# A change to a kernel

A Trainium2 kernel in raw Bass. Each change is traced through the code before it is run; then its result is given, and at the end why.

## The inputs

From the reference program:

~~~python
D_MODEL = 1024
BATCH = 1
SEQ = 128
DEPTH = 4
DEC_BATCH = 1
DEC_SEQ = 512
PAST_LEN = 128
GRID_W = 64
N_MIXERS = 3
N_HEADS = 16
N_KV_HEADS = 4
HEAD_DIM = D_MODEL // N_HEADS
Q_PER_KV = N_HEADS // N_KV_HEADS
QKV_DIM = (N_HEADS + 2 * N_KV_HEADS) * HEAD_DIM
WINDOW = 128
BLOCK = 128
ROPE_THETA = 10000.0
POOL_WINDOWS = (2, 4, 8, 16)
N_POOL_GROUPS = 4
POOL_GROUP_DIM = D_MODEL // N_POOL_GROUPS
N_FFT_GROUPS = 4
FFT_GROUP_DIM = D_MODEL // N_FFT_GROUPS
D_FF = ((8 * D_MODEL // 3 + 127) // 128) * 128
CONV_W = 3
EPS = 1e-6
NEG_INF = -1e30
N_ATTN_LAYERS = (DEPTH + 2) // 3
N_POOL_LAYERS = (DEPTH + 1) // 3
N_FFT_LAYERS = DEPTH // 3
kernel_name = 'hybrid_diffusion_prefix_trunk_step'
_drawn_inputs = setup_inputs
def setup_inputs(seed: int = 0) -> dict:
    key = jax.random.key(seed)
    ks = jax.random.split(key, 24)
    def nrm(k, shape, scale=1.0):
        return jax.random.normal(k, shape, jnp.float32) * scale
    cache_shape = (DEC_BATCH, N_ATTN_LAYERS, PAST_LEN, N_KV_HEADS, HEAD_DIM)
    return {
        'x_prompt': nrm(ks[0], (BATCH, SEQ, D_MODEL)),
        'x_sample': nrm(ks[1], (DEC_BATCH, DEC_SEQ, D_MODEL)),
        'cache_k': nrm(ks[2], cache_shape),
        'cache_v': nrm(ks[3], cache_shape),
        'c': nrm(ks[4], (DEC_BATCH, D_MODEL)),
        'c_ctx': nrm(ks[5], (D_MODEL,)),
        'norm_mix': 1.0 + nrm(ks[6], (DEPTH, D_MODEL), 0.1),
        'norm_ffn': 1.0 + nrm(ks[7], (DEPTH, D_MODEL), 0.1),
        'ada_w': nrm(ks[8], (DEPTH, D_MODEL, 6 * D_MODEL), 0.5 * D_MODEL ** -0.5),
        'ada_b': nrm(ks[9], (DEPTH, 6 * D_MODEL), 0.02),
        'attn_w_qkv': nrm(ks[10], (N_ATTN_LAYERS, D_MODEL, QKV_DIM), D_MODEL ** -0.5),
        'attn_q_norm': 1.0 + nrm(ks[11], (N_ATTN_LAYERS, HEAD_DIM), 0.1),
        'attn_k_norm': 1.0 + nrm(ks[12], (N_ATTN_LAYERS, HEAD_DIM), 0.1),
        'attn_sink': nrm(ks[13], (N_ATTN_LAYERS, N_HEADS)),
        'attn_w_o': nrm(ks[14], (N_ATTN_LAYERS, N_HEADS * HEAD_DIM, D_MODEL), (N_HEADS * HEAD_DIM) ** -0.5),
        'pool_w': nrm(ks[15], (N_POOL_LAYERS, N_POOL_GROUPS, POOL_GROUP_DIM, POOL_GROUP_DIM), POOL_GROUP_DIM ** -0.5),
        'pool_scale': 1.0 + nrm(ks[16], (N_POOL_LAYERS, D_MODEL), 0.1),
        'fnet_w': nrm(ks[17], (N_FFT_LAYERS, D_MODEL, D_MODEL), D_MODEL ** -0.5),
        'ffn_w_in': nrm(ks[18], (DEPTH, D_MODEL, 2 * D_FF), D_MODEL ** -0.5),
        'ffn_conv_w': nrm(ks[19], (DEPTH, CONV_W, 2 * D_FF), CONV_W ** -0.5),
        'ffn_conv_b': nrm(ks[20], (DEPTH, 2 * D_FF), 0.02),
        'ffn_w_out': nrm(ks[21], (DEPTH, D_FF, D_MODEL), D_FF ** -0.5),
    }
def setup_inputs(seed=0):
    import zlib
    import numpy as np
    out = dict(_drawn_inputs(seed))
    spreads = {}
    factors = {'cache_k': 3.174, 'attn_q_norm': 8.0, 'attn_sink': 8.0, 'ffn_conv_b': 5.079}
    for name, (base, spread) in spreads.items():
        noise = np.random.default_rng([zlib.crc32(name.encode()), seed]).standard_normal(out[name].shape)
        drawn = base * np.exp(spread * noise) if base else spread * noise
        out[name] = __import__('jax').numpy.asarray(drawn.astype(out[name].dtype))
    for name, factor in factors.items():
        out[name] = (out[name] * factor).astype(out[name].dtype)
    return out
~~~

## The kernel

This version passes the check below. Parts that the changes do not touch are left out, as marked.

~~~python
from contextlib import ExitStack
import numpy as np
import concourse.bass as bass
from concourse import mybir
F32 = mybir.dt.float32
F32R = mybir.dt.float32r
ALU = mybir.AluOpType
ACT = mybir.ActivationFunctionType
P = 128
D = 1024
KT = D // P
LAT, CTX = 512, 128
LAT0, CTX0 = 1, 514
NT = 644
NH = NT // 2
DEPTH = 4
KINDS = ("attn", "pool", "fnet", "attn")
HD = 64
NHEADS = 16
FF = 2816
FT = FF // P
HALF = FT // 2
AW = 256
NCH = 6 * D // AW
CT = AW // P
EPS = 1e-6
NEG = -1e30
WINDOWS = (2, 4, 8, 16)
REACH = 8
POOL_SPAN = [(max(P * b - REACH, 0), min(P * (b + 1) + REACH, LAT)) for b in range(LAT // P)]
POOL_AT = (0, P + REACH, P + REACH, 2 * P + 3 * REACH, 3 * P + 4 * REACH)
POOL_COLS = 4 * P + 4 * REACH
MIX_UNITS = {"attn": 20, "pool": 0, "fnet": 8}
FFN_UNITS = 2 * (2 * HALF + KT)
FIRST_CHUNKS = 2 * D // AW
# ... lines 36 to 39 left out
STREAMS = ((LAT0, LAT, 0), (CTX0, CTX, 1))
class Chain:
    def __init__(self, eng, sem):
        self.eng, self.sem, self.n, self.off = eng, sem, 0, 0
    def link(self, ins):
        self.n += 1
        ins.then_inc(self.sem, 1)
        self.eng.wait_ge(self.sem, self.n + self.off)
    def enter(self, i, per):
        self.off, self.start, self.per = i * per, self.n, per
    def leave(self, iterations):
        assert self.n - self.start == self.per
        self.off, self.n = 0, self.start + self.per * iterations
def build(nc, t):
    with ExitStack() as ctx:
        def sb(name, shape, dt=F32, stack=None):
            return (stack or ctx).enter_context(nc.sbuf_tensor(name, shape, dt))
        def sem(name):
            return ctx.enter_context(nc.semaphore(name))
# ... lines 59 to 64 left out
        ada_w = [sb(f"ada_w{s}", [P, KT, AW]) for s in range(2)]
# ... lines 66 to 74 left out
        conv = sb("conv", [P, DEPTH * 2 * FT, 4])
# ... lines 76 to 79 left out
        two_heads = sb("two_heads", [P, 2])
        ident = sb("ident", [P, P])
        pick = sb("pick", [P, 2])
# ... lines 83 to 98 left out
        tmp_store = sb("tmp_store", [P, 6 * (NT + 12)])
        with ExitStack() as a:
            f_hi = sb("f_hi", [P, HALF, NT], F32R, a)
            f_lo = sb("f_lo", [P, HALF, NT], F32R, a)
        with ExitStack() as a:
            qkv = sb("qkv", [P, 12, NT], F32, a)
            v_tok = sb("v_tok", [P, 5, 256], F32, a)
# ... lines 106 to 113 left out
            stat = sb("stat", [P, 2, 2, 8], F32, a)
        with ExitStack() as a:
            z = [sb(f"z{s}", [P, 5 * P], F32, a) for s in range(2)]
            h_whole = sb("h_whole", [P, KT, NT], F32, a)
            sb("unused_pool", [P, 2 * HALF * NT + 16 - 10 * P - KT * NT], F32, a)
            pool_tab = sb("pool_tab", [P, 4, POOL_COLS], F32, a)
        with ExitStack() as a:
            tab_hi = sb("tab_hi", [P, 10, 512], F32R, a)
            tab_lo = sb("tab_lo", [P, 10, 512], F32R, a)
            ctx_tab = sb("ctx_tab", [P, 256], F32, a)
            sb("unused_fnet", [P, 768], F32, a)
            with ExitStack() as b:
                ab_hi = sb("ab_hi", [P, 4, 512], F32R, b)
                ab_lo = sb("ab_lo", [P, 4, 512], F32R, b)
                ab_ctx = sb("ab_ctx", [P, 512], F32, b)
            tab_raw = sb("tab_raw", [P, 10, 512], F32, a)
        stage_store = sb("stage_store", [P, 64 * 256 + 64])
        assert stage_store is not None and tmp_store is not None
        ps = ctx.enter_context(nc.psum_tensor("ps", [P, 8, 512], F32))
        INV_LAT, INV_CTX, ADA_ROWS, ADA_COLS = 4, 5, 6, 7
        SUMS = slice(256, 266)
        Q0, K0, V0 = 4, 2, 0
        const_in = sem("const_in")
        x_in = sem("x_in")
        stage_in = sem("stage_in")
        raw_in = [sem(f"raw_in{s}") for s in range(2)]
# ... lines 140 to 154 left out
        u_padded = sem("u_padded")
        conv_init = sem("conv_init")
        rms_made = sem("rms_made")
        rstd_made = sem("rstd_made")
        xn_made = sem("xn_made")
        hh_made = sem("hh_made")
        hl_made = sem("hl_made")
        cond_made = sem("cond_made")
        ada_in = [sem(f"ada_in{s}") for s in range(2)]
        ada_mm = sem("ada_mm")
        ada_row = sem("ada_row")
        ada_col = sem("ada_col")
        ada_done = sem("ada_done")
        conv_done = sem("conv_done")
        silu_made = sem("silu_made")
        prod_made = sem("prod_made")
        fl_made = sem("fl_made")
        qk_ready = sem("qk_ready")
        v_turned = sem("v_turned")
# ... lines 174 to 198 left out
        def wait_taken(eng, u):
            eng.wait_ge(taken[u % 2], u // 2 + 1)
        def sq_base(layer, second):
            return SQ0[layer] + (KT + (10 if KINDS[layer] == "attn" else 0) if second else 0)
        def low_base(layer, second):
            return KT * (2 * layer + second - (layer > 1 or (layer == 1 and second)))
        def rms_base(layer, second):
            return RMS0[layer] + (1 + (10 if KINDS[layer] == "attn" else 0) if second else 0)
        def last_update(layer, second, kk):
            return UNIT0[layer] + (MIX_UNITS[KINDS[layer]] if second else 0) - KT + kk
        def explicit(layer, second):
            return KINDS[layer] in ("pool", "fnet") and not second
        def halves(ap):
            return ap.rearrange("p (a b) -> p a b", a=2)
        def z_product(s):
            return ps[:].rearrange("p b n -> p (b n)")[:, (4 + 2 * s) * 512:(4 + 2 * s) * 512 + 5 * P]
        def product(s):
            return ps[:, 2 * s:2 * s + 2, 0:NH]
        units = []
        for layer, kind in enumerate(KINDS):
            if kind == "attn":
                a = layer // 3
                units += [(KT, t["w_qkv"], 12 * a + n) for n in range(12)]
                units += [(KT, t["w_o"], KT * a + n) for n in range(KT)]
            elif kind == "fnet":
                units += [(KT, t["w_fnet"], n) for n in range(KT)]
            for half in range(2):
                units += [(KT, t["w_in"], (2 * layer + half) * 2 * HALF + n) for n in range(2 * HALF)]
                units += [(HALF, t["w_out"], (2 * layer + half) * KT + n) for n in range(KT)]
        assert len(units) == UNIT0[DEPTH]
        CONSTS = ((cond, "cond"), (ada_bias, "ada_bias"), (gains, "gains"), (pool_scale, "pool_scale"),
                  (pick, "pick"), (two_heads, "two_heads"), (ident, "ident"), (conv, "conv"),
                  (head_gain, "head_gain"), (sink, "sink"))
        JOINED = ((LAT0, CTX0 - LAT0, 0), (CTX0, CTX, 1))
        PADS = ((0, LAT0), (LAT0 + LAT, 1), (CTX0 + CTX, NT - CTX0 - CTX))
        N_SETUP = 5 + 2 * len(PADS)
        STAGE_IN = (5, 5, 5, 10)
        TOKEN_BLOCKS = [LAT0 + P * n for n in range(LAT // P)] + [CTX0]
        KEYS = ((128, 384), (0, 384), (0, 384), (0, 256), (128, 256))
        BLOCKS = ((1, 2, 3), (0, 1, 2, 3), (0, 1, 2, 3), (0, 1, 3), (1,))
        WORK = [(nb, tile) for nb in range(5) for tile in range(KT)]
        block = ctx.enter_context(nc.Block())
        @block.sync
        def _(sp):
            def load_unit(u, par, k, src):
                if not isinstance(u, int) or u >= 2:
                    sp.wait_ge(lo_made, u - 1)
                sp.dma_start(w_raw[par][:, 0:k, :], src).then_inc(raw_in[par], 16)
            def load_units(u0, n):
                for u in range(u0, u0 + n):
                    k, arr, row = units[u]
                    load_unit(u, u % 2, k, arr[row].rearrange("p (k c) -> p k c", k=k))
            def load_chunk(c, par, src):
                if not isinstance(c, int) or c >= 2:
                    sp.wait_ge(ada_mm, c - 1)
                sp.dma_start(ada_w[par][:], src).then_inc(ada_in[par], 16)
            def chunk_rows(c):
                return t["ada_w"][c].rearrange("p (k c) -> p k c", k=KT)
            def looped(arr, k, row):
                return arr[bass.ds(row, 1)].rearrange("a p (k c) -> p (a k) c", k=k)
            for dst, src in CONSTS:
                sp.dma_start(dst[:], t[src]).then_inc(const_in, 16)
            load_units(0, 2)
            for c in range(2):
                load_chunk(c, c, chunk_rows(c))
            sp.dma_start(x[:], t["x"]).then_inc(x_in, 16)
            for c in range(2, FIRST_CHUNKS):
                load_chunk(c, c % 2, chunk_rows(c))
            for layer, kind in enumerate(KINDS):
                u0 = UNIT0[layer]
                if layer and kind != "pool":
                    load_units(u0, 2)
                    sp.wait_ge(unit_done, u0)
                a = layer // 3
                if kind == "attn":
                    for dst, src in ((rope_cos[:], t["rope_cos"]), (rope_sin[:], t["rope_sin"]),
                                     (band[:], t["band"]), (ck[:], t["cache_k"][a]), (cv[:], t["cache_v"][a])):
                        sp.dma_start(dst, src).then_inc(stage_in, 16)
                elif kind == "fnet":
                    sp.dma_start(tab_raw[:, 0:6, :], t["dft"][4:10].rearrange("k p c -> p k c")).then_inc(tab_in[1], 16)
                    sp.dma_start(ctx_tab[:], t["dft_ctx"]).then_inc(ctx_tab_in, 16)
                for n in range(MIX_UNITS[kind]):
                    if n >= 2:
                        load_units(u0 + n, 1)
                    if layer == 0 and FIRST_CHUNKS + n < NCH:
                        load_chunk(FIRST_CHUNKS + n, n % 2, chunk_rows(FIRST_CHUNKS + n))
                if kind == "attn":
                    sp.wait_ge(qk_ready, 10 * (a + 1))
                    sp.wait_ge(qkv_out, 12 * (a + 1))
                    sp.dma_start(t["new_k"][a], qkv[:, K0:K0 + 2, CTX0:CTX0 + CTX]).then_inc(out_sent, 16)
                    sp.dma_start(t["new_v"][a], qkv[:, V0:V0 + 2, CTX0:CTX0 + CTX]).then_inc(out_sent, 16)
                if layer + 1 < DEPTH and KINDS[layer + 1] == "pool":
                    sp.wait_ge(o_done, 40 * (a + 1))
                    sp.dma_start(pool_tab[:], t["pool_tab"]).then_inc(pool_in, 16)
                for half in range(2):
                    ub = u0 + MIX_UNITS[kind] + half * (2 * HALF + KT)
                    up_row = (2 * layer + half) * 2 * HALF
                    if half and layer + 1 < DEPTH and KINDS[layer + 1] == "fnet":
                        sp.wait_ge(pool_done, KT)
                        sp.dma_start(tab_raw[:, 6:10, :],
                                     t["dft"][0:4].rearrange("k p c -> p k c")).then_inc(tab_in[0], 16)
                    c0 = NCH * (layer + 1) + half * NCH // 2
                    with sp.Fori(0, HALF // 2) as i:
                        for n in range(4):
                            load_unit(i * 4 + (ub + n), n % 2, KT, looped(t["w_in"], KT, i * 4 + (up_row + n)))
                            if n % 2 and layer + 1 < DEPTH:
                                if kind == "pool":
                                    sp.wait_ge(pool_done, KT)
                                c = i * 2 + (c0 + n // 2)
                                load_chunk(c, n // 2, looped(t["ada_w"], KT, c))
# ... lines 309 to 316 left out
                    if half and layer + 1 < DEPTH and KINDS[layer + 1] == "pool":
                        sp.wait_ge(ada_mm, NCH * (layer + 2))
                        sp.dma_start(ada_w[0][:], t["w_pool"]).then_inc(w_pool_in, 16)
            for o in range(KT):
                wait_taken(sp, UNIT0[DEPTH] - KT + o)
                sp.dma_start(t["y"][:, o, :], x[:, o, :]).then_inc(out_sent, 16)
            sp.wait_ge(out_sent, 16 * (4 + KT))
        @block.gpsimd
        def _(pool):
# ... lines 326 to 345 left out
        def _(pe):
            def unit(u, par, k, rhs, ready=None, prior=None, middle=None):
                pe.wait_ge(lo_made, u + 1)
                if prior is None or not isinstance(prior, int) or prior > 0:
                    pe.wait_ge(taken[par], prior)
                for kk in range(k):
                    if middle and kk == k // 2:
                        middle()
                    if ready:
                        ready(kk)
                    b_hi, b_lo = rhs(kk)
                    for n, (w, b) in enumerate(((w_hi, b_hi), (w_hi, b_lo), (w_lo, b_hi))):
                        for hf in range(2):
                            mm = pe.matmul(ps[:, 2 * par + hf, 0:NH], w[par][:, kk, :],
                                           b[:, hf * NH:(hf + 1) * NH],
                                           start=(kk == 0 and n == 0), stop=(kk == k - 1 and n == 2))
                mm.then_inc(unit_done, 1)
            def h_tiles(kk):
                return h_hi[:, kk, :], h_lo[:, kk, :]
            def f_tiles(kk):
                return f_hi[:, kk, :], f_lo[:, kk, :]
# ... lines 367 to 390 left out
            def block_sums(src, sel, cols):
                for tb in range(5):
                    at = TOKEN_BLOCKS[tb]
                    c0 = SUMS.start + 2 * tb
                    mm = pe.matmul(ps[:, INV_CTX, c0:c0 + cols], src[:, at:at + P], sel, start=True, stop=True)
                return mm
            def turn_back(r):
                pe.wait_ge(inv_made, r + 1)
                for tb in range(5):
                    out = ps[:, INV_LAT, tb * P:(tb + 1) * P] if tb < 4 else ps[:, INV_CTX, 0:P]
                    mm = pe.transpose(out, inv_wide[:, tb, :], ident[:])
                mm.then_inc(inv_turned, 1)
            def sum_squares(layer, second):
                m = 2 * layer + second
                pe.wait_ge(sq_added, (KT - 1) * (m + 1))
                if m:
                    pe.wait_ge(rstd_made, m)
                if second and KINDS[layer] == "attn":
                    pe.wait_ge(ol_made, 40 * (layer // 3 + 1))
                block_sums(sq_sum, ones[:], 1).then_inc(sum_done, 1)
            def sum_heads(layer, i):
                a = layer // 3
                pe.wait_ge(sq_made, SQ0[layer] + KT + i + 1)
                pe.wait_ge(rstd_made, 2 * layer + 1)
                if i:
                    pe.wait_ge(qk_normed, 10 * a + i)
                block_sums(sq[i % 2], two_heads[:], 2).then_inc(heads_summed, 1)
            def turn_heads(layer, i):
                turn_back(RMS0[layer] + 1 + i)
            def ada_multiply(c, par, turn):
                pe.wait_ge(ada_in[par], turn * 16 + 16)
                if not isinstance(c, int) or c >= 1:
                    pe.wait_ge(ada_row, c)
                for r in range(2):
                    for j in range(4):
                        mm = pe.matmul(ps[32 * j:32 * j + 32, ADA_ROWS, 0:AW], cond_act[:, 4 * r + j, :],
                                       ada_w[par][:, 4 * r + j, :], start=(r == 0), stop=(r == 1),
                                       skip_group_check=True)
                mm.then_inc(ada_mm, 1)
            def ada_turn(c):
                pe.wait_ge(ada_row, c + 1)
                if not isinstance(c, int) or c >= 1:
                    pe.wait_ge(ada_done, c)
                for n in range(CT):
                    mm = pe.matmul(ps[:, ADA_COLS, 2 * n:2 * n + 2], ada_rows[:, n * P:(n + 1) * P], pick[:],
                                   start=True, stop=True)
                mm.then_inc(ada_col, 1)
            pe.wait_ge(const_in, 16 * len(CONSTS))
            pe.wait_ge(setup_done, N_SETUP)
            pe.wait_ge(cond_made, 1)
            for c in range(FIRST_CHUNKS):
                ada_multiply(c, c % 2, c // 2)
                if c:
                    ada_turn(c - 1)
            ada_turn(FIRST_CHUNKS - 1)
            for layer, kind in enumerate(KINDS):
                u0 = UNIT0[layer]
                def first_layers_chunk(n):
                    c = FIRST_CHUNKS + n
                    if layer == 0 and c < NCH:
                        ada_multiply(c, c % 2, c // 2)
                    if layer == 0 and n and c - 1 < NCH:
                        ada_turn(c - 1)
                if explicit(layer, False):
                    sum_squares(layer, False)
                    turn_back(rms_base(layer, False))
                if kind == "attn":
                    a = layer // 3
                    unit_pair(u0, layer, False)
                    first_layers_chunk(0)
# ... lines 461 to 467 left out
                    if layer == 0:
                        ada_turn(FIRST_CHUNKS + 11)
                        pe.wait_ge(ada_done, FIRST_CHUNKS + 12)
                    sum_heads(layer, 9)
                    for v in range(2):
                        if v or a:
                            pe.wait_ge(v_ready, 2 * a + v)
                        for tb in range(5):
                            at = TOKEN_BLOCKS[tb]
                            mm = pe.transpose(ps[:, 6 + tb // 4, (tb % 4) * P:(tb % 4 + 1) * P],
                                              qkv[:, V0 + v, at:at + P], ident[:])
                        mm.then_inc(v_turned, 1)
                        if v == 0:
# ... lines 481 to 484 left out
                    def scores(w):
# ... lines 486 to 490 left out
                        for hd in range(2):
# ... lines 492 to 500 left out
                            mm.then_inc(s_done, 1)
                    def turn(w):
                        nb, _ = WORK[w - w0]
                        for hd in range(2):
                            pe.wait_ge(p_ready, 2 * w + hd + 1)
                            if w == w0:
                                pe.wait_ge(qk_normed, 10 * (a + 1))
                            if w - w0 >= 1:
                                pe.wait_ge(pt_made, 2 * (w - 1) + hd + 1)
                            for b in BLOCKS[nb]:
                                mm = pe.transpose(ps[:, 4 + hd, b * P:(b + 1) * P],
                                                  prob[w % 2][hd][:, b * P:(b + 1) * P], ident[:])
                            mm.then_inc(t_done, 1)
                    def values(w):
# ... lines 515 to 527 left out
                    for w in range(w0, w0 + 42):
                        if w < w0 + 40:
                            scores(w)
                        if w - w0 >= 2:
                            values(w - 2)
                        if 1 <= w - w0 <= 40:
                            turn(w - 1)
                    pe.wait_ge(ol_made, 40 * (a + 1))
                    for n in range(12, 20):
                        unit(u0 + n, n % 2, KT, h_tiles, None, (u0 + n) // 2)
                        if layer == 0 and FIRST_CHUNKS + n < NCH:
                            ada_multiply(FIRST_CHUNKS + n, n % 2, (FIRST_CHUNKS + n) // 2)
                        if layer == 0 and 12 < n <= NCH - FIRST_CHUNKS:
                            ada_turn(FIRST_CHUNKS + n - 1)
                elif kind == "pool":
                    def group_product(n):
                        par, g = n % 2, n // 2
                        pe.wait_ge(w_pool_in, 16)
                        pe.wait_ge(hh_made, KT * 2 * layer + 2 * g + 2)
                        pe.wait_ge(rstd_made, 2 * layer + 1)
                        if n >= 2:
                            pe.wait_ge(z_made, n - 1)
                        for tb in range(5):
                            at = TOKEN_BLOCKS[tb]
                            for kk in range(2):
                                mm = pe.matmul(ps[:, 4 + 2 * par + tb // 4, (tb % 4) * P:(tb % 4 + 1) * P],
                                               h_whole[:, 2 * g + kk, at:at + P], ada_w[0][:, n, kk * P:(kk + 1) * P],
                                               start=(kk == 0), stop=(kk == 1))
                        mm.then_inc(z_done, 1)
# ... lines 557 to 622 left out
                for half in range(2):
                    ub = u0 + MIX_UNITS[kind] + half * (2 * HALF + KT)
                    c0 = NCH * (layer + 1) + half * NCH // 2
                    fl0 = (2 * layer + half) * HALF
                    if half == 0:
                        unit_pair(ub, layer, True)
                    else:
                        unit(ub, 0, KT, h_tiles, None, ub // 2)
                        unit(ub + 1, 1, KT, h_tiles, None, ub // 2)
                    if not last:
                        ada_multiply(c0, 0, c0 // 2)
                    with pe.Fori(0, HALF // 2) as i:
                        for n in range(4):
                            u = ub + 2 + n
                            unit(i * 4 + u, n % 2, KT, h_tiles, None, i * 2 + u // 2)
                            if not last:
                                c = c0 + n // 2
                                if n % 2 == 0:
                                    ada_turn(i * 2 + c)
                                else:
                                    ada_multiply(i * 2 + (c + 1), (c + 1) % 2, i + (c + 1) // 2)
                    if not last:
                        ada_turn(c0 + HALF - 1)
                        ada_multiply(c0 + HALF, (c0 + HALF) % 2, (c0 + HALF) // 2)
                    def gated(kk):
                        pe.wait_ge(fl_made, fl0 + kk + 2)
                    unit(ub + 2 * HALF, 0, HALF, f_tiles, gated, (ub + 2 * HALF) // 2)
                    if not last:
                        ada_turn(c0 + HALF)
                    unit(ub + 2 * HALF + 1, 1, HALF, f_tiles, None, (ub + 2 * HALF) // 2)
                    with pe.Fori(0, KT // 2 - 1) as i:
                        for n in range(2):
                            u = i * 2 + (ub + 2 * HALF + 2 + n)
                            unit(u, n, HALF, f_tiles, None, i + (ub + 2 * HALF + 2) // 2)
        @block.scalar
        def _(act):
            def split_hi(u, par, k, turn):
                if not isinstance(u, int) or u >= 2:
                    act.wait_ge(unit_done, u - 1)
                act.wait_ge(raw_in[par], turn * 16 + 16)
                act.activation(w_hi[par][:, 0:k, :], w_raw[par][:, 0:k, :], ACT.Copy).then_inc(hi_made, 1)
            def split_next(u):
                if u + 2 < len(units):
                    split_hi(u + 2, u % 2, units[u + 2][0], (u + 2) // 2)
            def square_free(layer, second, kk):
                m = 2 * layer + second
                if kk == 0:
                    if m:
                        act.wait_ge(sum_done, m)
                elif kk >= 3:
                    act.wait_ge(sq_added, (KT - 1) * m + kk - 2)
                elif m:
                    act.wait_ge(sq_added, (KT - 1) * m)
                    if second and KINDS[layer] == "attn":
                        act.wait_ge(heads_summed, 10 * (layer // 3 + 1))
            def square(kk, src):
                dst = sq_sum if kk == 0 else sq[kk % 2]
                act.activation(dst[:], src, ACT.Square).then_inc(sq_made, 1)
            def square_tile(layer, second, kk):
                if layer == 0 and not second:
                    act.wait_ge(x_in, 16)
                elif KINDS[layer] == "pool" and second:
                    act.wait_ge(pool_taken, kk + 1)
                else:
                    wait_taken(act, last_update(layer, second, kk))
                square_free(layer, second, kk)
                square(kk, x[:, kk, :])
            def root(i, done, used, scale, cols):
                act.wait_ge(done, used)
                if i:
                    act.wait_ge(inv_made, i)
                act.activation(rms[:, :, 0:cols],
                               ps[:, INV_CTX, SUMS].rearrange("p (b c) -> p b c", c=2)[:, :, 0:cols], ACT.Sqrt,
                               bias=eps[:, 0:1], scale=scale).then_inc(rms_made, 1)
            def gained(layer, second, tiles):
                m = 2 * layer + second
                shift = 24 if second else 0
                for kk in tiles:
                    if kk == 0:
                        act.wait_ge(gain_made, m + 1)
                        act.activation(h_hi[:, :, SH0:NT], mods[layer % 2][:, shift:shift + KT, :], ACT.Copy)
                    for at, n, cnd in STREAMS:
                        op = act.activation(h_hi[:, kk, at:at + n], x[:, kk, at:at + n], ACT.Identity,
                                            scale=gain_now[:, kk, cnd:cnd + 1])
                    op.then_inc(hh_made, 1)
            def norm(layer, second, first=0):
                m = 2 * layer + second
                if not explicit(layer, second):
                    gained(layer, second, range(first, KT))
                root(rms_base(layer, second), sum_done, m + 1, 1.0 / D, 1)
            def shifted(layer, tiles):
                md = mods[layer % 2]
                for kk in tiles:
                    act.wait_ge(xn_made, KT * (layer - 1) + kk + 1)
                    for at, n, cnd in STREAMS:
                        dst = h_whole if KINDS[layer] == "pool" else h_hi
                        op = act.activation(dst[:, kk, at:at + n], xn[kk % 2][:, at:at + n], ACT.Identity,
                                            bias=md[:, kk, cnd:cnd + 1])
                    op.then_inc(hh_made, 1)
            def high_tables(rows):
                for n in rows:
                    act.wait_ge(tab_in[0 if n < 4 else 1], 16)
                    act.activation(tab_hi[:, n, :], tab_raw[:, (n + 6) % 10, :], ACT.Copy).then_inc(tabh_made, 1)
# ... lines 726 to 732 left out
            for layer, kind in enumerate(KINDS):
# ... lines 734 to 770 left out
                    def turned(w):
                        nb, _ = WORK[w - w0]
                        b0, b1 = BLOCKS[nb][0] * P, (BLOCKS[nb][-1] + 1) * P
                        if w - w0 >= 2:
                            act.wait_ge(o_done, w - 1)
                        for hd in range(2):
                            act.wait_ge(t_done, 2 * w + hd + 1)
                            act.activation(probT[w % 2][hd][:, b0:b1], ps[:, 4 + hd, b0:b1],
                                           ACT.Copy).then_inc(pt_made, 1)
                    def out_hi(w):
                        nb, tile = WORK[w - w0]
                        act.wait_ge(o_done, w + 1)
                        act.activation(h_hi[:, tile, TOKEN_BLOCKS[nb]:TOKEN_BLOCKS[nb] + P],
                                       ps[:, 6 + w % 2, 0:P], ACT.Copy).then_inc(oh_made, 1)
# ... lines 785 to 819 left out
                            shifted(layer, (2 * g + 4, 2 * g + 5))
                if kind != "pool":
                    for n in range(KT):
                        if n == KT - 1:
                            act.wait_ge(unit_done, u0 + MIX_UNITS[kind])
                            gained(layer, True, (0,))
                        split_next(u0 + MIX_UNITS[kind] - KT + n)
                        square_tile(layer, True, n)
                    norm(layer, True, 1)
                def up_step(u, par, half_u, pair, v, k_next):
                    isint = isinstance(v, int)
                    split_hi(u + 2, par, k_next, half_u + 1)
                    act.wait_ge(taken[par], half_u + 1)
                    act.wait_ge(conv_done, v + 1)
                    act.wait_ge(prod_made, pair + 1)
                    for at, n, cnd in STREAMS:
                        op = act.activation(u_pad[par][:, at + 1:at + 1 + n], scaled[par][:, at:at + n],
                                            ACT.Identity, bias=scaled[par][:, SH0 + cnd:SH0 + cnd + 1])
                    op.then_inc(u_padded, 1)
                    act.wait_ge(u_padded, v + 1)
                    act.wait_ge(cond_made, 1)
                    act.activation(conv_out[par][:], u_pad[par][:, 1:NT + 1], ACT.Identity,
                                   bias=conv[:, v, 3:4] if isint else conv[:, bass.ds(v, 1), 3],
                                   scale=conv[:, v, 1:2] if isint else conv[:, bass.ds(v, 1), 1]
                                   ).then_inc(conv_init, 1)
                    if par == 0:
                        act.wait_ge(conv_done, v + 3)
                        act.activation(gate_act[:], conv_out[0][:], ACT.Silu).then_inc(silu_made, 1)
                for half in range(2):
                    ub = u0 + MIX_UNITS[kind] + half * (2 * HALF + KT)
                    v0 = (2 * layer + half) * 2 * HALF
                    with act.Fori(0, HALF // 2) as i:
                        for n in range(4):
                            up_step(i * 4 + (ub + n), n % 2, i * 2 + (ub + n) // 2,
# ... lines 854 to 857 left out
                    if half == 0 or layer + 1 == DEPTH:
                        with act.Fori(0, KT // 2 - 1) as i:
                            for n in range(2):
                                split_hi(i * 2 + (ud + n + 2), n, HALF, i + (ud + 2) // 2)
# ... lines 862 to 883 left out
        def _(dve):
            own = Chain(dve, dve_own)
            def split_lo(u, par, k):
                dve.wait_ge(hi_made, u + 1)
                dve.tensor_tensor(w_lo[par][:, 0:k, :], w_raw[par][:, 0:k, :], w_hi[par][:, 0:k, :].bitcast(F32),
                                  ALU.subtract).then_inc(lo_made, 1)
            def split_next(u):
                if u + 2 < len(units):
                    split_lo(u + 2, u % 2, units[u + 2][0])
            def ada_copy(c):
                dve.wait_ge(ada_mm, c + 1)
                if not isinstance(c, int) or c >= 1:
                    dve.wait_ge(ada_col, c)
                dve.tensor_copy(ada_rows[:], ps[:, ADA_ROWS, 0:AW]).then_inc(ada_row, 1)
            def ada_add(c, layer, tile):
                dve.wait_ge(ada_col, c + 1)
                cols = ps[:, ADA_COLS, 0:2 * CT].rearrange("p (n c) -> p n c", c=2)
                if isinstance(tile, int):
                    sl = slice(tile, tile + CT)
                    dve.tensor_tensor(mods[layer % 2][:, sl, :], cols, ada_bias[:, layer, sl, :],
                                      ALU.add).then_inc(ada_done, 1)
                else:
                    dve.tensor_tensor(mods[layer % 2][:, bass.ds(tile, CT), :], cols,
                                      ada_bias[:, layer, bass.ds(tile, CT), :], ALU.add).then_inc(ada_done, 1)
            def invert(r, cols):
                dve.wait_ge(rms_made, r + 1)
                if r:
                    dve.wait_ge(inv_turned, r)
                dve.reciprocal(inv_rms[:, :, 0:cols], rms[:, :, 0:cols]).then_inc(inv_small, 1)
                dve.wait_ge(inv_small, r + 1)
                dve.tensor_copy(inv_wide[:].rearrange("p b (c n) -> p b c n", c=cols),
                                inv_rms[:, :, 0:cols].unsqueeze(3).broadcast_to((P, 5, cols, P // cols))
                                ).then_inc(inv_made, 1)
            def gain(layer, second):
                m = 2 * layer + second
                md = mods[layer % 2]
                dve.wait_ge(ada_done, NCH * (layer + 1) if m else FIRST_CHUNKS)
                sc = 32 if second else 8
                dve.scalar_tensor_tensor(gain_now[:], md[:, sc:sc + KT, :], 1.0,
                                         gains[:, layer, int(second), :, :], ALU.add, ALU.mult).then_inc(gain_made, 1)
                dve.wait_ge(gain_made, m + 1)
                if KINDS[layer] == "pool" and not second:
                    own.link(dve.tensor_tensor(pool_gate[:], md[:, 16:16 + KT, :], pool_scale[:], ALU.mult))
# ... lines 927 to 940 left out
            def norm(layer, second, first=0):
                m = 2 * layer + second
                r = rms_base(layer, second)
                if first == 0:
                    gain(layer, second)
                if m == 0:
                    dve.wait_ge(x_in, 16)
                if not explicit(layer, second):
                    gained_low(layer, second, range(first, KT))
                invert(r, 1)
                dve.wait_ge(inv_turned, r + 1)
                dve.tensor_copy(rstd[:, LAT0:LAT0 + LAT], ps[:, INV_LAT, :])
                dve.tensor_copy(rstd[:, CTX0:CTX0 + CTX], ps[:, INV_CTX, 0:CTX]).then_inc(rstd_made, 1)
                dve.wait_ge(rstd_made, m + 1)
# ... lines 955 to 977 left out
            def rescale(u, par):
                dve.wait_ge(unit_done, u + 1)
                dve.tensor_tensor(halves(scaled[par][:]), product(par), halves(rstd[:]),
                                  ALU.mult).then_inc(taken[par], 1)
            def update(u, par, o, gate):
                dve.wait_ge(unit_done, u + 1)
                for at, n, bank, col, cnd in ((1, NH - 1, 0, 1, 0), (NH, LAT + 1 - NH, 1, 0, 0),
                                              (CTX0, CTX, 1, CTX0 - NH, 1)):
                    if isinstance(o, int):
                        xt, gt = x[:, o, at:at + n], gate[:, o, cnd:cnd + 1]
                    else:
                        xt = x[:, bass.ds(o, 1), at:at + n].rearrange("p a n -> p (a n)")
                        gt = gate[:, bass.ds(o, 1), cnd]
                    op = dve.scalar_tensor_tensor(xt, ps[:, 2 * par + bank, col:col + n], gt, xt,
                                                  ALU.mult, ALU.add)
                op.then_inc(taken[par], 1)
# ... lines 994 to 1002 left out
            for layer, kind in enumerate(KINDS):
                u0 = UNIT0[layer]
                def split_tables(rows):
                    for n in rows:
                        dve.wait_ge(tabh_made, n + 1)
                        dve.tensor_tensor(tab_lo[:, n, :], tab_raw[:, (n + 6) % 10, :], tab_hi[:, n, :].bitcast(F32),
                                          ALU.subtract).then_inc(tabl_made, 1)
# ... lines 1010 to 1078 left out
                    def normed(w):
                        nb, _ = WORK[w - w0]
                        lo, hi = KEYS[nb]
                        hi = 512 if nb < 4 else hi
                        dve.wait_ge(exp_made, 2 * w + 2)
                        st = stat[:, w % 2, :, :]
                        own.link(dve.tensor_tensor(st[:, :, 4:5], st[:, :, 2:3], st[:, :, 3:4], ALU.add))
                        own.link(dve.reciprocal(st[:, :, 5:6], st[:, :, 4:5]))
                        for hd in range(2):
                            dve.tensor_scalar(prob[w % 2][hd][:, lo:hi], prob[w % 2][hd][:, lo:hi],
                                              st[:, hd, 5:6], None, ALU.mult).then_inc(p_ready, 1)
                    def out_lo(w):
                        nb, tile = WORK[w - w0]
                        cols = slice(TOKEN_BLOCKS[nb], TOKEN_BLOCKS[nb] + P)
                        dve.wait_ge(oh_made, w + 1)
                        dve.tensor_tensor(h_lo[:, tile, cols], ps[:, 6 + w % 2, 0:P],
                                          h_hi[:, tile, cols].bitcast(F32), ALU.subtract).then_inc(ol_made, 1)
# ... lines 1096 to 1144 left out
                                    op = dve.scalar_tensor_tensor(x[:, n, at:at + m], ps[:, 2 * (n % 2) + cnd, 0:m],
                                                                  gate[:, n, cnd:cnd + 1], x[:, n, at:at + m],
                                                                  ALU.mult, ALU.add)
                                op.then_inc(pool_taken, 1)
                norm(layer, True, 0 if kind == "pool" else 1)
                gate = mods[layer % 2][:, 40:40 + KT, :]
                last = layer + 1 == DEPTH
                if kind == "attn":
                    dve.wait_ge(out_sent, 32 * (layer // 3 + 1))
                def up_step(u, par, v, pair, tile, k_next, c=None, c_tile=None, c_end=None, c_end_tile=None):
                    isint = isinstance(v, int)
                    cw = (lambda n: conv[:, v, n:n + 1]) if isint else (lambda n: conv[:, bass.ds(v, 1), n])
                    rescale(u, par)
                    split_lo(u + 2, par, k_next)
                    dve.wait_ge(conv_init, v + 1)
                    own.link(dve.scalar_tensor_tensor(conv_out[par][:], u_pad[par][:, 0:NT], cw(0),
                                                      conv_out[par][:], ALU.mult, ALU.add))
                    dve.scalar_tensor_tensor(conv_out[par][:], u_pad[par][:, 2:NT + 2], cw(2), conv_out[par][:],
                                             ALU.mult, ALU.add).then_inc(conv_done, 1)
                    if par == 0:
                        if c is not None:
                            ada_copy(c)
                    else:
                        dve.wait_ge(silu_made, pair + 1)
                        dve.wait_ge(conv_done, v + 3)
                        dve.wait_ge(fl_made, pair + 1)
                        dve.tensor_tensor(prod[:], gate_act[:], conv_out[1][:], ALU.mult).then_inc(prod_made, 1)
                        dve.wait_ge(prod_made, pair + 2)
                        if isint:
                            fh, fl = f_hi[:, tile, :], f_lo[:, tile, :]
                        else:
                            fh, fl = (ff[:, bass.ds(tile, 1), :].rearrange("p a n -> p (a n)") for ff in (f_hi, f_lo))
                        own.link(dve.tensor_scalar(fh, prod[:], 1.0, None, ALU.mult))
                        dve.tensor_tensor(fl, prod[:], fh.bitcast(F32), ALU.subtract).then_inc(fl_made, 1)
                        if c is not None:
                            ada_add(c, layer + 1, c_tile)
                        if c_end is not None:
                            ada_copy(c_end)
                for half in range(2):
                    ub = u0 + MIX_UNITS[kind] + half * (2 * HALF + KT)
                    v0 = (2 * layer + half) * 2 * HALF
                    ch = half * NCH // 2
                    c0 = NCH * (layer + 1) + ch
                    with dve.Fori(0, HALF // 2) as i:
                        own.enter(i, 6)
# ... lines 1190 to 1248 left out
    pick = np.zeros((P, 2), f)
# ... lines 1250 to 1256 left out
def lay_out(i):
    def token_columns(lat, ctx_rows):
        out = np.zeros((P, KT, NT), np.float32)
        for rows, at in ((lat, LAT0), (ctx_rows, CTX0)):
            out[:, :, at:at + len(rows)] = rows.T.reshape(KT, P, len(rows)).transpose(1, 0, 2)
        return out
    def unit_rows(w, k):
        lead = w.shape[:-2]
        n = w.shape[-1] // P
        w = w.reshape(lead + (k, P, n, P))
        w = np.moveaxis(w, (-2, -3), (len(lead), len(lead) + 1))
        return w.reshape(-1, P, k * P)
    def column(v):
        v = v.reshape(v.shape[:-1] + (-1, P))
        return np.moveaxis(v, -1, 0)
    def twice(v):
        return np.repeat(v[..., None], 2, -1)
# ... lines 1274 to 1281 left out
    conv = np.concatenate([i["ffn_conv_w"], i["ffn_conv_b"][:, None]], 1)
    conv = column(conv)[:, :, :, pairs].transpose(0, 1, 3, 2).reshape(P, DEPTH * 2 * FT, 4)
    head_gain = np.stack([np.tile(i["attn_q_norm"], (1, 2)), np.tile(i["attn_k_norm"], (1, 2))], -1)
# ... lines 1285 to 1305 left out
def kernel(**inputs):
# ... lines 1307 to 1312 left out
    t = {k[3:]: nc.dram_tensor(k, v.shape, F32, kind="ExternalInput").ap() for k, v in arrays.items()}
    for name, shape in (("y", (P, KT, NT)), ("new_k", (2, P, 2, CTX)), ("new_v", (2, P, 2, CTX))):
        t[name] = nc.dram_tensor(f"out_{name}", shape, F32, kind="ExternalOutput").ap()
# ... lines 1316 to 1322 left out
~~~

## The check

Each version is built for the chip and then run in the instruction-level simulator with its race detector on. The run must end, and the outputs must be finite and agree with the reference within bounds. A version can fail by a data race, a semaphore race, a deadlock, NaN or inf, wrong values, a read of memory that it has not written, or a refusal by the build. The simulator fills memory that was never written with NaN and refuses most reads of bytes that still belong to an earlier tile. The race detector takes semaphore waits and drains, with what follows from them, as order. Queue order serves between TensorE's matmuls and transposes, except in the row-tile case below; on another engine it does not order a compute instruction's write after an earlier compute instruction's read, whatever the distance. It also counts as data races, when nothing orders them, two engines on one PSUM bank and 32-partition quadrant, reads included; two matmuls from different row tiles of one tiling mode into one bank and quadrant; and two Pool instructions in which different Q7 cores both read or both write the same 16 partitions, the cores being counted from each operand's start partition. A wait on an engine's compute instruction covers its earlier compute instructions. Most reads of SBUF or PSUM bytes last written under another tensor's name are refused, padding included.

## Change 1, to the kernel above

~~~diff
--- before.py
+++ after.py
@@ -127,6 +127,8 @@
                 ab_lo = sb("ab_lo", [P, 4, 512], F32R, b)
                 ab_ctx = sb("ab_ctx", [P, 512], F32, b)
             tab_raw = sb("tab_raw", [P, 10, 512], F32, a)
+        with ExitStack() as a:
+            first_w = [sb(f"first_w{c}", [P, KT, AW], F32, a) for c in range(2, FIRST_CHUNKS)]
         stage_store = sb("stage_store", [P, 64 * 256 + 64])
         assert stage_store is not None and tmp_store is not None
         ps = ctx.enter_context(nc.psum_tensor("ps", [P, 8, 512], F32))
@@ -161,6 +163,8 @@
         hl_made = sem("hl_made")
         cond_made = sem("cond_made")
         ada_in = [sem(f"ada_in{s}") for s in range(2)]
+        first_in = [sem(f"first_in{c}") for c in range(2, FIRST_CHUNKS)]
+        conv_in = sem("conv_in")
         ada_mm = sem("ada_mm")
         ada_row = sem("ada_row")
         ada_col = sem("ada_col")
@@ -227,7 +231,7 @@
                 units += [(HALF, t["w_out"], (2 * layer + half) * KT + n) for n in range(KT)]
         assert len(units) == UNIT0[DEPTH]
         CONSTS = ((cond, "cond"), (ada_bias, "ada_bias"), (gains, "gains"), (pool_scale, "pool_scale"),
-                  (pick, "pick"), (two_heads, "two_heads"), (ident, "ident"), (conv, "conv"),
+                  (pick, "pick"), (two_heads, "two_heads"), (ident, "ident"),
                   (head_gain, "head_gain"), (sink, "sink"))
         JOINED = ((LAT0, CTX0 - LAT0, 0), (CTX0, CTX, 1))
         PADS = ((0, LAT0), (LAT0 + LAT, 1), (CTX0 + CTX, NT - CTX0 - CTX))
@@ -258,12 +262,14 @@
                 return arr[bass.ds(row, 1)].rearrange("a p (k c) -> p (a k) c", k=k)
             for dst, src in CONSTS:
                 sp.dma_start(dst[:], t[src]).then_inc(const_in, 16)
-            load_units(0, 2)
             for c in range(2):
                 load_chunk(c, c, chunk_rows(c))
             sp.dma_start(x[:], t["x"]).then_inc(x_in, 16)
             for c in range(2, FIRST_CHUNKS):
-                load_chunk(c, c % 2, chunk_rows(c))
+                sp.dma_start(first_w[c - 2][:], chunk_rows(c)).then_inc(first_in[c - 2], 16)
+            load_units(0, 2)
+            sp.dma_start(conv[:], t["conv"]).then_inc(conv_in, 16)
+            sp.wait_ge(ada_mm, FIRST_CHUNKS)
             for layer, kind in enumerate(KINDS):
                 u0 = UNIT0[layer]
                 if layer and kind != "pool":
@@ -417,14 +423,21 @@
                 block_sums(sq[i % 2], two_heads[:], 2).then_inc(heads_summed, 1)
             def turn_heads(layer, i):
                 turn_back(RMS0[layer] + 1 + i)
+            def chunk_turn(c):
+                return c // 2 if c < 2 else c // 2 - (FIRST_CHUNKS - 2) // 2
             def ada_multiply(c, par, turn):
-                pe.wait_ge(ada_in[par], turn * 16 + 16)
+                if isinstance(c, int) and 2 <= c < FIRST_CHUNKS:
+                    weights = first_w[c - 2]
+                    pe.wait_ge(first_in[c - 2], 16)
+                else:
+                    weights = ada_w[par]
+                    pe.wait_ge(ada_in[par], turn * 16 + 16)
                 if not isinstance(c, int) or c >= 1:
                     pe.wait_ge(ada_row, c)
                 for r in range(2):
                     for j in range(4):
                         mm = pe.matmul(ps[32 * j:32 * j + 32, ADA_ROWS, 0:AW], cond_act[:, 4 * r + j, :],
-                                       ada_w[par][:, 4 * r + j, :], start=(r == 0), stop=(r == 1),
+                                       weights[:, 4 * r + j, :], start=(r == 0), stop=(r == 1),
                                        skip_group_check=True)
                 mm.then_inc(ada_mm, 1)
             def ada_turn(c):
@@ -439,7 +452,7 @@
             pe.wait_ge(setup_done, N_SETUP)
             pe.wait_ge(cond_made, 1)
             for c in range(FIRST_CHUNKS):
-                ada_multiply(c, c % 2, c // 2)
+                ada_multiply(c, c % 2, chunk_turn(c))
                 if c:
                     ada_turn(c - 1)
             ada_turn(FIRST_CHUNKS - 1)
@@ -448,7 +461,7 @@
                 def first_layers_chunk(n):
                     c = FIRST_CHUNKS + n
                     if layer == 0 and c < NCH:
-                        ada_multiply(c, c % 2, c // 2)
+                        ada_multiply(c, c % 2, chunk_turn(c))
                     if layer == 0 and n and c - 1 < NCH:
                         ada_turn(c - 1)
                 if explicit(layer, False):
@@ -630,7 +643,7 @@
                         unit(ub, 0, KT, h_tiles, None, ub // 2)
                         unit(ub + 1, 1, KT, h_tiles, None, ub // 2)
                     if not last:
-                        ada_multiply(c0, 0, c0 // 2)
+                        ada_multiply(c0, 0, chunk_turn(c0))
                     with pe.Fori(0, HALF // 2) as i:
                         for n in range(4):
                             u = ub + 2 + n
@@ -640,10 +653,10 @@
                                 if n % 2 == 0:
                                     ada_turn(i * 2 + c)
                                 else:
-                                    ada_multiply(i * 2 + (c + 1), (c + 1) % 2, i + (c + 1) // 2)
+                                    ada_multiply(i * 2 + (c + 1), (c + 1) % 2, i + chunk_turn(c + 1))
                     if not last:
                         ada_turn(c0 + HALF - 1)
-                        ada_multiply(c0 + HALF, (c0 + HALF) % 2, (c0 + HALF) // 2)
+                        ada_multiply(c0 + HALF, (c0 + HALF) % 2, chunk_turn(c0 + HALF))
                     def gated(kk):
                         pe.wait_ge(fl_made, fl0 + kk + 2)
                     unit(ub + 2 * HALF, 0, HALF, f_tiles, gated, (ub + 2 * HALF) // 2)
@@ -826,6 +839,8 @@
                         split_next(u0 + MIX_UNITS[kind] - KT + n)
                         square_tile(layer, True, n)
                     norm(layer, True, 1)
+                if layer == 0:
+                    act.wait_ge(conv_in, 16)
                 def up_step(u, par, half_u, pair, v, k_next):
                     isint = isinstance(v, int)
                     split_hi(u + 2, par, k_next, half_u + 1)
@@ -1151,6 +1166,8 @@
                 last = layer + 1 == DEPTH
                 if kind == "attn":
                     dve.wait_ge(out_sent, 32 * (layer // 3 + 1))
+                if layer == 0:
+                    dve.wait_ge(conv_in, 16)
                 def up_step(u, par, v, pair, tile, k_next, c=None, c_tile=None, c_end=None, c_end_tile=None):
                     isint = isinstance(v, int)
                     cw = (lambda n: conv[:, v, n:n + 1]) if isint else (lambda n: conv[:, bass.ds(v, 1), n])
~~~

### Trace

1. The diff, hunk by hunk:
 - A new overlay stack holds `first_w`, six tiles [P, 8, 256] F32 for chunks 2..7.
 - New semaphores `first_in` (six) and `conv_in`.
 - `conv` leaves `CONSTS`.
 - Sync: `load_units(0, 2)` moves later, chunks 2..7 go to `first_w`, `conv` is loaded last, and `sp.wait_ge(ada_mm, FIRST_CHUNKS)` is added.
 - TensorE: new `chunk_turn`. `ada_multiply` picks `first_w` or `ada_w`.
 - The call in the first loop, the one in `first_layers_chunk`, and three calls in the FFN part take `chunk_turn`.
 - ScalarE and VectorE wait for `conv_in` in layer 0 before `up_step`.

2. Constants: `FIRST_CHUNKS` = 2·1024/256 = 8, `NCH` = 6·1024/256 = 24, `CT` = 2, `HALF` = 11, `MIX_UNITS["attn"]` = 20.

3. Space. Each `first_w` tile takes 8·256·4 = 8192 bytes per partition, six take 49152. The stack `a` closes before `stage_store`, whose 16448 floats are 65792 bytes over the same base. The new tiles lie inside a range that is already reserved, so total space does not grow.

4. Do the DMAs into `first_w` meet other users of the range? `qkv` covers 12·644·4 = 30912 bytes from the same base. It is filled from unit products, and unit 0 follows all eight first `ada_multiply` calls on TensorE. Matmuls complete in program order, as the Trainium skill's TensorE page states, so a wait on `unit_done` covers those reads. The staging DMAs of `rope_cos`, `band`, `ck` and `cv` come after `sp.wait_ge(ada_mm, FIRST_CHUNKS)`, which is met only once chunk 7 is multiplied. The setup writes of the gpsimd block are left out, so whether they touch this range cannot be read.

5. Who writes `first_w` before the first read? Chunk 2 waits `first_in[0]` >= 16, chunk 7 waits `first_in[5]` >= 16; each semaphore has one DMA. Layout and slices match `ada_w[par][:, 4 * r + j, :]`. Operand types are unchanged. This closes.

6. `conv`. TensorE does not read it. ScalarE reads `conv[:, v, 3:4]` and column 1 in `up_step`; VectorE reads columns 0 and 2. Both now wait `conv_in` >= 16 before layer 0's `up_step`, and later layers follow on the same engines. The PE wait `16 * len(CONSTS)` becomes 16·9 = 144 with nine loads, so that count still agrees.

7. The moved `load_units(0, 2)`. Units 0 and 1 skip the `lo_made` wait, and their DMAs still precede units 2 and up. The sync queue then holds at `ada_mm` >= 8. Does TensorE need anything later on that queue for chunks 0..7? It needs `cond_made`, `setup_done`, `const_in`, `ada_in` for chunks 0 and 1, and `first_in`, all issued before the wait. `ada_row` and `ada_done` come from VectorE and need those products plus `ada_bias`. The first norm comes from `x_in`, also issued. No cycle is visible here.

8. Count `ada_in` anew. Before the change, parity 0 received chunks 0, 2, 4, 6, 8, ..., so chunk c was arrival c//2. Now parity 0 receives 0, 8, 10, 12, ...; parity 1 receives 1, 9, 11, .... Arrival index of c >= 8 is c//2 − 3. `chunk_turn(8)` = 4 − 3 = 1, waiting for 32; chunks 0 and 8 give 32. `chunk_turn(9)` = 1, likewise 32.

9. The overwrite guard for chunk 8: `load_chunk` waits `ada_mm` >= 7, beyond chunk 0's read of `ada_w[0]`. Chunk 9 waits 8, beyond chunk 1. Good.

10. Dynamic calls in the FFN. In layer 0, half 0, c0 = 24. Chunk 24: `chunk_turn` = 9, wait 160; parity 0 arrivals 0, 8, ..., 24 number 1 + 9 = 10, giving 160. Inside `Fori`, chunk i·2 + 25 waits on index i + 9; for i = 0, arrivals 1, 9, ..., 25 number 10. For i = 4, chunk 33 is index 13, and arrivals 1, 9, ..., 33 number 14. The end call for chunk 35 gives 17 − 3 = 14, arrivals number 15. All match.

11. Are all callers of `ada_multiply` covered? The printed calls are the first loop, `first_layers_chunk`, the three FFN ones, and one more in the attention branch, in the output projection loop `for n in range(12, 20)`: `ada_multiply(FIRST_CHUNKS + n, n % 2, (FIRST_CHUNKS + n) // 2)`. No hunk touches it: the diff passes from line 448 to line 630 with the offset constant at +13. It keeps the old index.

12. Run that call for n = 12, layer 0: c = 20, par = 0, turn = 10. As c is an int but not below 8, it takes `ada_w[0]` and `pe.wait_ge(ada_in[0], 176)`. Parity 0 arrivals up to chunk 20 are 0, 8, 10, 12, 14, 16, 18, 20: eight, value 128. Is 176 reachable from later loads?

13. The sync queue in layer 0: n = 12 loads chunk 20 after `ada_mm` >= 19, n = 13 loads chunk 21 after `ada_mm` >= 20. For n = 14, `load_chunk(22, ...)` does `sp.wait_ge(ada_mm, 21)`. TensorE has finished chunks 0..19, so `ada_mm` = 20 and chunk 20 is the one stuck. Even with chunk 22 loaded the value would be 144, and 176 needs chunk 26, which lies in the FFN loop behind chunk 20's product. Nothing else increments `ada_in[0]` in the printed lines. The cycle is closed: TensorE waits on the load queue and the load queue waits on TensorE.

14. Is the stall met on every schedule? The counts are fixed and not timing dependent. The earlier calls (chunks 8..19 through `first_layers_chunk`, with `ada_turn(FIRST_CHUNKS + 11)` finishing chunk 19) use right counts, so attention in layer 0 runs and the halt comes at its output projection. ScalarE and VectorE then run out of `unit_done`.

15. Weighing. The only earlier open point is the hidden gpsimd setup against the new overlay, which nothing printed supports as a fault. The missed call site is certain: it waits for 176 where at most 128 can arrive. Forecast: the run should stop with TensorE at chunk 20's `ada_in[0]` wait and sync at `ada_mm` >= 21, a deadlock.

Verdict before the run: it deadlocks (chance of passing: 2 in 100).

### Result

The version deadlocked.

~~~text
DeadlockException: Deadlock detected!
simulate(): machine quiescent with 6 timeline(s) still parked — deadlock:
  Core 0: PE waits for SP, SP waits for PE.
  The program has branches, so an instruction said to be still to come may never run.
  Core 0: PE is stuck at I-3273 (EventSemaphore, just before kernel.py:439): ada_in0 (Sem129) is 128 and must be >= 176. SP I-134 (DMACopy, kernel.py:258) would add 16, but SP is stuck at it; 12 more instructions would add to it.
  Core 0: SP is stuck at I-134 (DMACopy, kernel.py:258): ada_mm (Sem138) is 20 and must be >= 21. PE I-3281 (Matmult, kernel.py:439) would add 1, but comes 8 instructions after I-3273, where PE is stuck; 27 more instructions would add to it.
  Core 0: PL is stuck at I-1080 (TensorTensor, kernel.py:350): sq_made (Sem111) is 19 and must be >= 20. ACT I-13013 (Activation, kernel.py:693) would add 1, but comes 3 instructions after I-13008, where ACT is stuck; 58 more instructions would add to it.
  Core 0: DVE is stuck at I-16971 (EventSemaphore, just before kernel.py:912): ada_mm (Sem138) is 20 and must be >= 21. PE I-3281 (Matmult, kernel.py:439) would add 1, but comes 8 instructions after I-3273, where PE is stuck; 27 more instructions would add to it.
  Core 0: ACT is stuck at I-13008 (EventSemaphore, just before kernel.py:676): unit_done (Sem107) is 13 and must be >= 14. PE I-3331 (Matmult, kernel.py:365) would add 1, but comes 57 instructions after I-3273, where PE is stuck; 114 more instructions would add to it.
~~~

## Trying a fix

Steps 11 to 13 of the trace already found it. TensorE's `ada_in0` at 128, short of 176, is chunk 20's old index 10; sync's `ada_mm` at 20, short of 21, is `load_chunk` for chunk 22. The untouched call in `range(12, 20)` must take `chunk_turn`.

~~~diff
--- before.py
+++ after.py
@@ -550,5 +550,5 @@
                         unit(u0 + n, n % 2, KT, h_tiles, None, (u0 + n) // 2)
                         if layer == 0 and FIRST_CHUNKS + n < NCH:
-                            ada_multiply(FIRST_CHUNKS + n, n % 2, (FIRST_CHUNKS + n) // 2)
+                            ada_multiply(FIRST_CHUNKS + n, n % 2, chunk_turn(FIRST_CHUNKS + n))
                         if layer == 0 and 12 < n <= NCH - FIRST_CHUNKS:
                             ada_turn(FIRST_CHUNKS + n - 1)
~~~

Chunks 20 and 21 now get index 7 and wait for 128, chunks 22 and 23 index 8 and wait for 144, exactly what their parities receive. Chunk 24 then needs 160, the tenth arrival on `ada_in[0]`. The patch adds no wait and no space. What remains is a fault after layer 0's attention that the halt hid, such as in the `conv` waits or the FFN indices; the printed counts speak against one, so a pass is likely. Chance of passing: 94 in 100.

The patched version passed the check.

The run confirms the corrected index and shows no further fault behind the stall; the patched version was not run on a chip. The patch cures the fault: the wait now asks for the increments that arrive, no order is added, and the separate `first_w` buffers and the later `conv` load stay. The printed code shows no other call to mend. The `conv` and unit-load hunks were not tested alone.

## Why change 1 failed

A wait must count the increments that its semaphore still receives; the code and the message bear this out. Before change 1 the plain c // 2 was right, since chunks 2, 4 and 6 also raised `ada_in[0]`. A chip would hang too (not run), since the counts do not depend on timing; the Trainium skill's page on debugging hangs names an unsatisfiable semaphore wait as a usual cause.

The trace in hindsight. The forecast before the first run was right, and steps 11 to 13 decided it. Step 14 places the halt correctly at the output projection, but its last sentence is only half right: ScalarE stopped on `unit_done`, while VectorE stopped on `ada_mm`, in the wait of `ada_copy`.

Step 11 counts only the printed calls; the message names a line inside `ada_multiply`, not its caller, and the count of 176 together with `ada_mm` at 20 picks out the call for chunk 20. In step 13, "176 needs chunk 26" holds: arrivals 0, 8, 10, ..., 26 number 11.

Steps 4 and 15 left open the gpsimd setup over `first_w`, on left-out lines. The patched version keeps that overlay and passed the check, which settles the doubt for the simulator only.

To carry over. When a change adds increments to a semaphore that several waits count, or takes some off, list every wait on it, at each call site that passes an index, and recount the arrivals for each.
